# A change to a kernel

A Trainium2 kernel in Tile. Each change is traced through the code before it is run; then its result is given, and at the end why.

## The inputs

From the reference program:

~~~python
D_MODEL = 1024
BATCH = 1
SEQ = 256
DEPTH = 2
GRID_W = 64
CTX_LEN = 256
HEAD_DIM = 64
D_MIX = D_MODEL
LRU_WIDTH = D_MIX // 2
LRU_HEADS = LRU_WIDTH // HEAD_DIM
SC_WIDTH = D_MIX // 4
SC_GROUPS = SC_WIDTH // HEAD_DIM
CM_WIDTH = D_MIX // 4
CM_HEADS = CM_WIDTH // HEAD_DIM
CHUNK = 128
LRU_CONV = 4
LRU_CONV_LEFT = 2
SC_CONV = 3
SC_CONV_LEFT = 1
LRU_C = 8.0
D_FF = 2816
N_SUB = 3
EPS = 1e-6
D_IN = 2 * LRU_WIDTH + 3 * SC_WIDTH + 2 * CM_WIDTH
IN_OFFSETS = (LRU_WIDTH, 2 * LRU_WIDTH, 2 * LRU_WIDTH + SC_WIDTH, 2 * LRU_WIDTH + 2 * SC_WIDTH,
              2 * LRU_WIDTH + 3 * SC_WIDTH, 2 * LRU_WIDTH + 3 * SC_WIDTH + CM_WIDTH)
kernel_name = "hybrid_rglru_shortconv_chunkmlp_dit"
_first_inputs = setup_inputs
_narrow_inputs = setup_inputs
~~~

The reference program's inputs, by name, type and shape:

~~~text
x: float32 [1, 256, 1024]
c: float32 [1, 1024]
ctx: float32 [1, 256, 1024]
c_ctx: float32 [1024]
w_mod: float32 [2, 1024, 9216]
b_mod: float32 [2, 9216]
norm_pre: float32 [2, 3, 1024]
norm_post: float32 [2, 3, 1024]
ffn_w_in: float32 [2, 2, 1024, 5632]
ffn_w_out: float32 [2, 2, 2816, 1024]
w_mix_in: float32 [2, 1024, 2304]
w_mix_out: float32 [2, 1024, 1024]
lru_conv_w: float32 [2, 4, 512]
lru_conv_b: float32 [2, 512]
lru_w_r: float32 [2, 2, 8, 64, 64]
lru_b_r: float32 [2, 2, 512]
lru_w_i: float32 [2, 2, 8, 64, 64]
lru_b_i: float32 [2, 2, 512]
lru_lambda: float32 [2, 2, 512]
sc_conv_w: float32 [2, 3, 256]
sc_conv_b: float32 [2, 256]
cm_w_s: float32 [2, 4, 128, 128]
cm_b_s: float32 [2, 4, 128]
~~~

## The kernel

This version passes the check below.

~~~python
from contextlib import ExitStack
import concourse.bass as bass
import concourse.tile as tile
from concourse import mybir
from concourse._compat import with_exitstack
from concourse.masks import make_identity
F32 = mybir.dt.float32
F32R = mybir.dt.float32r
I32 = mybir.dt.int32
AF = mybir.ActivationFunctionType
OP = mybir.AluOpType
P = 128
D = 1024
KT = D // P
SEQ = 256
T = 2 * SEQ
DEPTH = 2
FF = 2816
NJ = FF // P
PARTS = (6, 8, 8)
JMAX = max(PARTS)
NPART = len(PARTS)
NMIX = 18
EPS = 1e-6
SEGS = ((0, SEQ), (SEQ, T))
GRID_W = 64
NT, NRAW, NSPL = 28, 4, 6
SKEW = 7
NTMP = 3
NSQ = 3
JACC = 'gvg'
FIRST = 2
LAG = (3.5, 4.0, 3.0)
MANUAL2 = {mybir.EngineType.PE, mybir.EngineType.DVE}
PRE = (1, 1, 0, 1, 0, 0, 0, 1, 2)
OUT_AT = ((0, 0), (0, 1), (1, 0), (1, 1), (2, 0), (3, 0), (4, 0), (5, 0))
LATE = ((0,), (1, 2, 3))
MANUAL = {mybir.EngineType.PE}
ORDER = ("C1 C0 u1 G0 C3 C2 D0 c0 x0 G1 S0 c1 G2 x1 D1 D2 G3 b0 g3 b1 S1 D3 v0 u0 m0 g2 S3 m1 S2",
         "c0 x0 C1 g3 C0 g2 C2 C3 G1 G0 D1 D0 u1 v0 G3 b0 m1 S0 c1 u0 S1 w0 x1 b1 w1 m0 G2 D2 p1 w2 w3 w4 w5 w6 w7 p2 p3 p4 p5 "
         "D3 S3 p6 S2 p0 p7")
PUMP = {(0, 0): (2, 2, 2), (0, 1): (0, 2, 1), (1, 0): (0, 2, 1)}
STEPS = ("x0 x1 x2 x3 q0 c0 a0 a1 a2 a3 t0 r0 u0 u1 y0 s0 w0 f0 w1 h0 u2 q1 *8 w2 r1 s1 *8 u3 f1 w3 h1 u4 w4 u5 w5 *3 "
         "q2 q3 r2 s2 f2 h2 *8 r3 s3 f3 h3 *8 d0 e0 z0 l0")
F_ACT = "vavavava"
MANUAL0 = {mybir.EngineType.SP, mybir.EngineType.PE, mybir.EngineType.DVE, mybir.EngineType.Activation}
_VECS = [
    ("norm_pre", DEPTH * 3 * KT), ("norm_post", DEPTH * 3 * KT), ("b_mod", DEPTH * 9 * KT),
    ("conv_w", DEPTH * 4 * 4), ("conv_b", DEPTH * 4), ("b_r", DEPTH * 2 * 4), ("b_i", DEPTH * 2 * 4),
    ("sc_w", DEPTH * 3 * 2), ("sc_b", DEPTH * 2), ("cvec", KT * 2),
]
_OFF, _n = {}, 0
for _name, _k in _VECS:
    _OFF[_name] = _n
    _n += _k
NVEC = _n
@with_exitstack
def backbone(ctx: ExitStack, tc: tile.TileContext, xT, vecs, crow, w_mod, w_in, w_out, w_mi, w_mo, w_lru, w_cm, b_cm, lam, out):
    nc = tc.nc
    ve, sc, gp, te = nc.vector, nc.scalar, nc.gpsimd, nc.tensor
    const = ctx.enter_context(tc.tile_pool(name="const", bufs=1))
    wp = ctx.enter_context(tc.tile_pool(name="wp", bufs=3))
    tp = ctx.enter_context(tc.tile_pool(name="tp", bufs=2))
    hp = ctx.enter_context(tc.tile_pool(name="hp", bufs=3))
    sp = ctx.enter_context(tc.tile_pool(name="sp", bufs=6))
    ps = ctx.enter_context(tc.tile_pool(name="ps", bufs=6, space=bass.MemoryType.PSUM))
    ps_st = ctx.enter_context(tc.tile_pool(name="ps_st", bufs=2, space=bass.MemoryType.PSUM))
    cnt = [0]
    def nm(s):
        cnt[0] += 1
        return f"{s}_{cnt[0]}"
    def tt_(dt=F32, shape=(P, T)):
        return tp.tile(list(shape), dt, tag="t", name=nm("t"), bufs=NT)
    def pbank():
        return ps.tile([P, 512], F32, tag="mm", name=nm("mm"))
    class Products:
        def __init__(self):
            self.clock, self.later, self.inside = 0.0, [], False
        def matmul(self, dst, lhsT, rhs, start, stop):
            te.matmul(dst, lhsT=lhsT, rhs=rhs, start=start, stop=stop)
            self.clock += max(rhs.free_size(), 64) * (4 if rhs.dtype == F32 else 1) / 2400
            while not self.inside and self.later and self.later[0][0] <= self.clock:
                self.next()
        def after(self, us, f):
            self.later.append((self.clock + us, f))
            self.later.sort(key=lambda e: e[0])
        def next(self):
            f = self.later.pop(0)[1]
            self.inside = True
            f()
            self.inside = False
    pe = Products()
    vec = const.tile([P, NVEC], F32, name="vec")
    nc.sync.dma_start(vec, vecs)
    x = const.tile([P, KT, T], F32, name="x")
    hh = const.tile([P, KT, T], F32R, name="hh")
    hl = const.tile([P, KT, T], F32R, name="hl")
    def V(name, i, n=1):
        o = _OFF[name] + i
        return vec[:, o:o + n]
    ident = const.tile([P, P], F32, name="ident")
    make_identity(nc, ident)
    power = const.tile([P, 4], F32, name="power")
    gp.memset(power, -0.5)
    ones = const.tile([P, P], F32, name="ones")
    ve.memset(ones, 1.0)
    zc = const.tile([P, SEQ + 2], F32, name="zc")
    zl = const.tile([P, SEQ // GRID_W, GRID_W + 2], F32, name="zl")
    gp.memset(zc, 0.0)
    gp.memset(zl, 0.0)
    wcm = const.tile([P, 4, P], F32, name="wcm")
    bcm = const.tile([P, 2, P], F32, name="bcm")
    nl = DEPTH * 8
    lamt = const.tile([P, nl], F32, name="lamt")
    lt = const.tile([P, 8, nl], F32, name="lt")
    euler = const.tile([P, nl], F32, name="euler")
    gp.memset(euler, 2.718281828459045)
    s4 = const.tile([P, nl], F32, name="s4")
    s8 = const.tile([P, nl], F32, name="s8")
    cs = const.tile([P, KT, 32], F32, name="cs")
    pick = const.tile([P, 2], F32, name="pick")
    cb = const.tile([P, 2, D], F32, name="cb")
    junk = const.tile([P, D], mybir.dt.bfloat16, name="junk")
    modv = [const.tile([P, 9, KT, 2], F32, name=f"modv{l}") for l in range(DEPTH)]
    def split(src, hi, lo, hi_eng=None):
        if hi_eng == "v":
            ve.tensor_copy(hi, src)
        else:
            sc.copy(hi, src)
        ve.tensor_tensor(lo, src, hi.bitcast(F32), op=OP.subtract)
    def load_split(src, shape, park=None):
        raw = wp.tile(shape, F32, tag="raw", name=nm("raw"), bufs=NRAW)
        nc.sync.dma_start(raw, src)
        if park is None:
            hi = wp.tile(shape, F32R, tag="hi", name=nm("hi"), bufs=NSPL)
            lo = wp.tile(shape, F32R, tag="lo", name=nm("lo"), bufs=NSPL)
        else:
            o = (P * park + SEQ) % T
            hi, lo = (t[:, :shape[1], o:o + P] for t in (hh, hl))
        h = shape[1] // 2
        for a, b in ((0, h), (h, shape[1])):
            split(raw[:, a:b], hi[:, a:b], lo[:, a:b])
        return hi, lo
    def mod_tile(l, v, m):
        raw = wp.tile([P, KT, P], F32, tag="raw", name=nm("raw"), bufs=NRAW)
        nc.sync.dma_start(raw, w_mod[l, v, m])
        for s in range(2):
            ve.scalar_tensor_tensor(junk, raw.rearrange("p k c -> p (k c)"), 1.0, cb[:, s],
                                    op0=OP.mult, op1=OP.mult, accum_out=modv[l][:, v, m, s:s + 1])
    def mod_finish(l, v, m0, m1, sums=None):
        n = m1 - m0
        part = modv[l][:, v, m0:m1, :]
        vb = lambda name, o: V(name, o + m0, n).unsqueeze(2).to_broadcast([P, n, 2])
        ve.tensor_tensor(part, part if sums is None else sums, vb("b_mod", (l * 9 + v) * KT), op=OP.add)
        i, kind = v // 3, v % 3
        if kind == 1:
            ve.scalar_tensor_tensor(part, part, 1.0, vb("norm_pre", (l * 3 + i) * KT), op0=OP.add, op1=OP.mult)
        elif kind == 2:
            ve.scalar_tensor_tensor(part, part, 0.5 if i != 1 else 1.0, vb("norm_post", (l * 3 + i) * KT),
                                    op0=OP.mult, op1=OP.mult)
    have = {(0, 0), (0, 1)}
    def mod_stream():
        for l in range(DEPTH):
            for v in range(9):
                if (l, v) in have:
                    continue
                for m in range(KT):
                    mod_tile(l, v, m)
                    if m == KT - 1:
                        mod_finish(l, v, 0, KT)
                        have.add((l, v))
                    yield
    stream = mod_stream()
    def pump(n=1):
        for _ in range(n):
            next(stream, None)
    def need(l, v):
        while (l, v) not in have:
            pump()
    def mcol(l, v, m, s):
        return modv[l][:, v, m, s:s + 1]
    def rsqrt(ms, n):
        v = sp.tile([P, n], F32, tag="rs", name=nm("rs"), bufs=4)
        gp.tensor_tensor(v, ms, power[:, :n], op=OP.pow)
        return v
    def diag(r):
        dg = sp.tile([P, 2, P], F32, tag="dg", name=nm("dg"), bufs=2)
        for tt in range(2):
            ve.tensor_scalar(dg[:, tt], ident, r[:, tt:tt + 1], None, op0=OP.mult)
        return dg
    def broadcast(dg):
        rb = ps_st.tile([P, SEQ], F32, tag="st", name=nm("rb"))
        pe.matmul(rb, lhsT=ones, rhs=dg.rearrange("p a b -> p (a b)"), start=True, stop=True)
        return rb
    def pre_norm(s, rb, l, i, m):
        a, b = SEGS[s]
        A, B = mcol(l, 3 * i + 1, m, s), mcol(l, 3 * i, m, s)
        tmp = hp.tile([P, SEQ], F32, tag="tmp", name=nm("tmp"), bufs=NTMP)
        ve.tensor_tensor(tmp, x[:, m, a:b], rb, op=OP.mult)
        sc.activation(hh[:, m, a:b], tmp, AF.Identity, scale=A, bias=B)
        sc.activation(tmp, tmp, AF.Identity, scale=A, bias=B)
        ve.tensor_tensor(hl[:, m, a:b], tmp, hh[:, m, a:b].bitcast(F32), op=OP.subtract)
    def post_norm(s, rb, y, l, i, m):
        a, b = SEGS[s]
        z = hp.tile([P, SEQ], F32, tag="tmp", name=nm("z"), bufs=NTMP)
        ve.tensor_tensor(z, y[m][:, a:b], rb, op=OP.mult)
        ve.scalar_tensor_tensor(x[:, m, a:b], z, mcol(l, 3 * i + 2, m, s), x[:, m, a:b], op0=OP.mult, op1=OP.add)
    def mm3(dst, wh, wl, mh, ml, ks):
        ops = [(wh(k), x(k)) for k in ks[:-1] for x in (mh, ml)] + [(wl(k), mh(k)) for k in ks[:-1]]
        k = ks[-1]
        ops += [(wh(k), mh(k)), (wh(k), ml(k)), (wl(k), mh(k))]
        for i, (w, x_) in enumerate(ops):
            pe.matmul(dst, lhsT=w, rhs=x_, start=(i == 0), stop=(i == len(ops) - 1))
    def col_mm(w, a, b):
        hi, lo = w
        p = pbank()
        mm3(p[:, :b - a], lambda k: hi[:, k, :], lambda k: lo[:, k, :],
            lambda k: hh[:, k, a:b], lambda k: hl[:, k, a:b], range(KT))
        return p
    def front(ws, plan, done):
        for a, b, us in plan:
            n = b - a
            per = 512 // n
            for s in (0, 1):
                while a <= SEGS[s][0] and SEGS[s][1] <= b and s not in fresh:
                    pe.next()
            aps = []
            for i in range(0, len(us), per):
                p = pbank()
                aps += [p[:, n * j:n * j + n] for j in range(min(per, len(us) - i))]
            for k in range(KT):
                for i, (u, p) in enumerate(zip(us, aps)):
                    hi, lo = ws[u]
                    first, last = i % per == 0, i % per == per - 1 or i == len(us) - 1
                    for j, (w, h) in enumerate(((hi, hh), (hi, hl), (lo, hh))):
                        pe.matmul(p, lhsT=w[:, k, :], rhs=h[:, k, a:b],
                                  start=(first and k == 0 and j == 0), stop=(last and k == KT - 1 and j == 2))
            done(us, aps, a, b)
    def out_phase(ms, load, ah, al, y, nk, ranges_of, on_y, part, nparts, npump=0):
        done = {}
        for m, a, b in ranges_of:
            if m not in done:
                done[m] = load(m)
            hi, lo = done[m]
            p = pbank()
            mm3(p[:, :b - a], lambda k: hi(k), lambda k: lo(k),
                lambda k: ah[k][:, a:b], lambda k: al[k][:, a:b], range(nk))
            if part == 0:
                sc.copy(y[m][:, a:b], p[:, :b - a])
            else:
                ve.tensor_tensor(y[m][:, a:b], y[m][:, a:b], p[:, :b - a], op=OP.add)
            if part == nparts - 1:
                on_y(m, a, b)
            if part < nparts - 1:
                pump(npump)
    def ranges(segs, skew, turn=False):
        if len(segs) == 1:
            return [(m, *SEGS[segs[0]]) for m in range(KT)]
        r = [(m, 0, T) for m in range(KT - skew)]
        for s in segs[::-1] if turn else segs:
            r += [(m, *SEGS[s]) for m in range(KT - skew, KT)]
        return r
    def parked(segs, m, turn=False):
        if len(segs) == 1:
            return m - 2 if 2 <= m < 6 else None
        i = m - (KT - SKEW) - 1
        return i + 2 * turn if i in (0, 1) else None
    msq = {}
    class Norms:
        def __init__(self, segs, y, l, i, nxt, last=False):
            self.segs, self.y, self.l, self.i, self.nxt = segs, y, l, i, nxt
            self.ready = False
        def start(self):
            l, i, nxt = self.l, self.i, self.nxt
            need(l, 3 * i + 2)
            if nxt:
                need(nxt[0], 3 * nxt[1])
                need(nxt[0], 3 * nxt[1] + 1)
            self.nq = 3 if nxt else 1
            self.acc = [tt_() for _ in range(self.nq)]
            self.n = {s: 0 for s in self.segs}
            self.ready = True
        def on_y(self, m, a, b):
            if not self.ready:
                self.start()
            for s in self.segs:
                if a <= SEGS[s][0] and SEGS[s][1] <= b:
                    self.add(s, m)
        def add(self, s, m):
            a, b = SEGS[s]
            y, G = self.y[m][:, a:b], mcol(self.l, 3 * self.i + 2, m, s)
            n = self.n[s]
            self.n[s] += 1
            acc = [t[:, a:b] for t in self.acc]
            q = acc if n == 0 else [hp.tile([P, SEQ], F32, tag="sq", name=nm("sq"), bufs=NSQ) for _ in acc]
            sc.activation(q[0], y, AF.Square)
            if self.nq > 1:
                sc.activation(q[1], y, AF.Square, scale=G)
                ve.scalar_tensor_tensor(q[2], y, G, x[:, m, a:b], op0=OP.mult, op1=OP.mult)
            if n:
                for c in range(self.nq):
                    (gp if JACC[c] == "g" else ve).tensor_tensor(acc[c], acc[c], q[c], op=OP.add)
            if n == KT - 1:
                pe.after(LAG[0], lambda: self.scales(s, acc))
        def scales(self, s, acc):
            st = ps_st.tile([P, self.nq, 2, 2], F32, tag="st", name=nm("st"))
            for c, t in enumerate(acc):
                for tt in range(2):
                    pe.matmul(st[:, c, tt], lhsT=t[:, tt * P:(tt + 1) * P], rhs=ones[:, 0:2],
                              start=c == 0 and tt == 0, stop=c == self.nq - 1 and tt == 1)
            w = sp.tile([P, 5, 2], F32, tag="ms", name=nm("ms"), bufs=4)
            ve.tensor_scalar(w[:, 0], st[:, 0, :, 0], 1.0 / D, EPS, op0=OP.mult, op1=OP.add)
            r1 = rsqrt(w[:, 0], 2)
            if self.nxt:
                ve.tensor_scalar(w[:, 1], st[:, 1, :, 0], 1.0 / D, None, op0=OP.mult)
                ve.tensor_scalar(w[:, 2], st[:, 2, :, 0], 2.0 / D, None, op0=OP.mult)
            dgs = [diag(r1)]
            if self.nxt:
                for u, v, o in ((w[:, 1], w[:, 2], w[:, 3]), (w[:, 3], msq[s], w[:, 4])):
                    for c in range(2):
                        ve.scalar_tensor_tensor(o[:, c:c + 1], u[:, c:c + 1], r1[:, c:c + 1], v[:, c:c + 1],
                                                op0=OP.mult, op1=OP.add)
                msq[s] = const.tile([P, 2], F32, name=nm("msq"))
                ve.tensor_scalar(msq[s], w[:, 4], EPS, None, op0=OP.max)
                dgs.append(diag(rsqrt(msq[s], 2)))
            pe.after(LAG[1], lambda: self.update(s, dgs))
        def update(self, s, dgs):
            rb = broadcast(dgs[0])
            for m in range(FIRST if self.nxt else KT):
                post_norm(s, rb, self.y, self.l, self.i, m)
                if not self.nxt:
                    a, b = SEGS[s]
                    nc.sync.dma_start(out[:, m], x[:, m, a:b])
            if self.nxt:
                pe.after(LAG[2], lambda: self.forward(s, rb, dgs[1]))
        def forward(self, s, rb, dg):
            rb2 = broadcast(dg)
            for m in range(KT):
                pre_norm(s, rb2, *self.nxt[:2], m)
                if m + FIRST < KT:
                    post_norm(s, rb, self.y, self.l, self.i, m + FIRST)
            fresh.add(s)
    fresh = set()
    ahead = []
    def ffn(l, f, segs, nxt, plan, skew_out, last=False, turn=False):
        i = 2 * f
        npump = PUMP.get((l, f), (0, 0, 0))
        lo_t, hi_t = SEGS[segs[0]][0], SEGS[segs[-1]][1]
        y = [tt_() for _ in range(KT)]
        norms = Norms(segs, y, l, i, nxt, last)
        for part in range(NPART):
            nj = PARTS[part]
            jb = sum(PARTS[:part])
            ah, al = [None] * nj, [None] * nj
            def evac(j, pg, pu, a, b):
                sg = hp.tile([P, T], F32, tag="sg", name=nm("sg"), bufs=2)
                sc.activation(sg[:, :b - a], pg[:, :b - a], AF.Silu)
                ve.tensor_tensor(sg[:, :b - a], sg[:, :b - a], pu[:, :b - a], op=OP.mult)
                if ah[j] is None:
                    ah[j], al[j] = tt_(F32R), tt_(F32R)
                split(sg[:, :b - a], ah[j][:, a:b], al[j][:, a:b])
            def load_in(j):
                return [ahead.pop(0) if ahead else load_split(w_in[l, f, 2 * (jb + j) + h], [P, KT, P]) for h in range(2)]
            j0 = 0
            if part == 0 and callable(plan):
                with tc.manual_schedule(engines=MANUAL0):
                    j0 = plan(evac)
                fresh.update(segs)
            elif part == 0:
                j0 = (max(u for _, _, us in plan for u in us) + 1) // 2
                def done(us, aps, a, b):
                    for i in range(0, len(us), 2):
                        evac(us[i] // 2, aps[i], aps[i + 1], a, b)
                front([w for j in range(j0) for w in load_in(j)], plan, done)
            fresh.clear()
            for j in range(j0, nj):
                evac(j, *[col_mm(w, lo_t, hi_t) for w in load_in(j)], lo_t, hi_t)
                if j < nj - 2:
                    pump(npump[min(part, 1)])
            def load(m):
                hi, lo = load_split(w_out[l, f, part, m][:, :nj], [P, nj, P],
                                    parked(segs, m, turn) if part == NPART - 1 and len(segs) == 2 else None)
                return (lambda k: hi[:, k, :]), (lambda k: lo[:, k, :])
            final = part == NPART - 1
            out_phase(range(KT), load, ah, al, y, nj, ranges(segs, skew_out if final else 0, turn),
                      norms.on_y, part, NPART, npump[2])
    def mixer_consts(l):
        nc.sync.dma_start(wcm, w_cm[l])
        for hpair in range(2):
            for par in range(2):
                row = b_cm[l, 2 * hpair + par]
                src = bass.AP(tensor=row.tensor, offset=row.offset, ap=[[0, 64], [1, P]])
                nc.sync.dma_start(bcm[64 * par:64 * par + 64, hpair, :], src)
    def mixer(l, segs, nxt, plan, skew_out, order_of, next_unit=None):
        a0, b0 = SEGS[segs[0]][0], SEGS[segs[-1]][1]
        n0 = b0 - a0
        if l:
            mixer_consts(l)
        def load_mi(j, shape=(P, KT, P)):
            return load_split(w_mi[l, j].rearrange("p (k c) -> p k c", c=shape[2]), list(shape))
        xp, gates = [], {}
        for c in range(4):
            t = tt_(shape=(P, 2, SEQ + 3))
            gp.memset(t[:, :, 0:2], 0.0)
            gp.memset(t[:, :, SEQ + 2:SEQ + 3], 0.0)
            xp.append(t)
        def done(us, aps, a, b):
            for u, p in zip(us, aps):
                if u < 4:
                    sc.copy(xp[u][:, a // SEQ, 2:2 + SEQ], p)
                else:
                    if u - 4 not in gates:
                        gates[u - 4] = tt_()
                    sc.activation(gates[u - 4][:, a:b], p, AF.Gelu_apprx_tanh)
        n_front = max(u for _, _, us in plan for u in us) + 1
        first = dict(g=4, c=10, x=12, b=8, u=14)
        rest = []
        for part in order_of.split():
            if part == "v0":
                rest += [16, 17]
            elif part[0] in first:
                j = first[part[0]] + int(part[1])
                rest += [j] * (j >= n_front)
        units = [lambda j=j: load_mi(j, (P, 4, 256) if j >= 16 else (P, KT, P)) for j in list(range(n_front)) + rest]
        if len(segs) == 2:
            units += [lambda m=m: load_split(w_mo[l, m], [P, KT, P], parked(segs, m)) for m in range(KT)]
        queue = []
        def unit(ahead=2):
            while units and len(queue) <= ahead:
                queue.append(units.pop(0)())
            return queue.pop(0)
        front([unit(n_front - 1) for _ in range(n_front)], plan, done)
        fresh.clear()
        oh, ol = [None] * 8, [None] * 8
        def put(k, t):
            if len(segs) == 1:
                oh[k] = t
                return
            oh[k], ol[k] = tt_(F32R), tt_(F32R)
            split(t[:, a0:b0], oh[k][:, a0:b0], ol[k][:, a0:b0])
        def gate(c):
            if c not in gates:
                p = col_mm(unit(), a0, b0)
                gates[c] = tt_()
                sc.activation(gates[c][:, a0:b0], p[:, :n0], AF.Gelu_apprx_tanh)
        def conv(c):
            xc = tt_()
            o = xc.rearrange("p (s t) -> p s t", s=2)
            cw = lambda k: V("conv_w", (l * 4 + k) * 4 + c)
            sc.activation(o, xp[c][:, :, 0:SEQ], AF.Identity, scale=cw(0), bias=V("conv_b", l * 4 + c))
            for k in range(1, 4):
                ve.scalar_tensor_tensor(o, xp[c][:, :, k:k + SEQ], cw(k), o, op0=OP.mult, op1=OP.add)
            return xc
        xcs, rs, ix, es = {}, {}, {}, {}
        heads = [(c, d, (l * 2 + d) * 4 + c) for c in range(4) for d in range(2)]
        def lru_conv(c):
            xcs[c] = conv(c)
        def lru_gates(c):
            wbd = tp.tile([P, 4, P], F32, tag="wbd", name=nm("wbd"))
            nc.sync.dma_start(wbd, w_lru[l, c])
            for c, d, b in heads[2 * c:2 * c + 2]:
                pr = pbank()
                pe.matmul(pr, lhsT=wbd[:, 2 * d, :], rhs=xcs[c], start=True, stop=True)
                r = rs[c, d] = tt_()
                sc.activation(r, pr, AF.Sigmoid, bias=V("b_r", b))
                pi = pbank()
                pe.matmul(pi, lhsT=wbd[:, 2 * d + 1, :], rhs=xcs[c], start=True, stop=True)
                i = ix[c, d] = tt_()
                sc.activation(i, pi, AF.Sigmoid, bias=V("b_i", b))
                ve.tensor_tensor(i, i, xcs[c], op=OP.mult)
        def lru_decay(c):
            for c, d, b in heads[2 * c:2 * c + 2]:
                e, r = tt_(), rs[c, d]
                sc.activation(e, r, AF.Exp, scale=s8[:, b:b + 1])
                sc.activation(r, r, AF.Tanh, scale=s4[:, b:b + 1])
                ve.scalar_tensor_tensor(e, e, 1.0, r, op0=OP.add, op1=OP.mult)
                ve.scalar_tensor_tensor(r, e, 2.0, e, op0=OP.subtract, op1=OP.mult)
                ve.tensor_scalar(e, e, -1.0, 1.0, op0=OP.mult, op1=OP.add)
                es[c, d] = e
        def lru_scan(c):
            for c, d, _ in heads[2 * c:2 * c + 2]:
                e, h, b = es[c, d], rs[c, d], ix[c, d]
                sc.activation(h, h, AF.Sqrt, scale=-1.0)
                ve.tensor_tensor(b, b, h, op=OP.mult)
                if d == 0:
                    ve.tensor_tensor_scan(h, e, b, 0.0, op0=OP.mult, op1=OP.add)
                else:
                    r1, r2 = slice(SEQ - 1, None, -1), slice(T - 1, SEQ - 1, -1)
                    ve.tensor_tensor_scan(h[:, r1], e[:, r1], b[:, r1], 0.0, op0=OP.mult, op1=OP.add)
                    ve.tensor_tensor_scan(h[:, r2], e[:, r2], b[:, r2], h[:, 0:1], op0=OP.mult, op1=OP.add)
            h = rs[c, 1]
            ve.tensor_tensor(h[:, a0:b0], h[:, a0:b0], rs[c, 0][:, a0:b0], op=OP.add)
            ve.tensor_tensor(h[:, a0:b0], h[:, a0:b0], gates[c][:, a0:b0], op=OP.mult)
            put(c, h)
        sc_o, sc_p = {}, {}
        def short_c(q):
            p = col_mm(unit(), a0, b0)
            sc_o[q] = tt_()
            sc.copy(sc_o[q][:, a0:b0], p[:, :n0])
        def short_x(q):
            px = col_mm(unit(), a0, b0)
            o = sc_o[q]
            sw = lambda k: V("sc_w", (l * 3 + k) * 2 + q)
            for s in segs:
                a, b = SEGS[s]
                if s == 0:
                    ve.tensor_tensor(zc[:, 1:1 + SEQ], o[:, a:b], px[:, a - a0:b - a0], op=OP.mult)
                    zi = lambda k: zc[:, k:k + SEQ]
                    oo = o[:, a:b]
                else:
                    r4 = lambda t: t.rearrange("p (r w) -> p r w", w=GRID_W)
                    ve.tensor_tensor(zl[:, :, 1:1 + GRID_W], r4(o[:, a:b]), r4(px[:, a - a0:b - a0]), op=OP.mult)
                    zi = lambda k: zl[:, :, k:k + GRID_W]
                    oo = r4(o[:, a:b])
                ve.tensor_scalar(oo, zi(0), sw(0), V("sc_b", l * 2 + q), op0=OP.mult, op1=OP.add)
                for k in range(1, 3):
                    ve.scalar_tensor_tensor(oo, zi(k), sw(k), oo, op0=OP.mult, op1=OP.add)
        def short_b(q):
            o = sc_o[q]
            p = col_mm(unit(), a0, b0)
            ve.tensor_tensor(o[:, a0:b0], o[:, a0:b0], p[:, :n0], op=OP.mult)
            put(4 + q, o)
        vs = {}
        def chunk_v():
            wv = [unit(), unit()]
            for tt in range(a0 // P, b0 // P):
                tok = slice(tt * P, tt * P + P)
                p = pbank()
                mm3(p[:, :256], lambda k: hh[:, k, tok], lambda k: hl[:, k, tok],
                    lambda k: wv[k // 4][0][:, k % 4, :], lambda k: wv[k // 4][1][:, k % 4, :], range(KT))
                if tt % 2 == 0:
                    vt = tt_()
                vs[tt] = vt[:, (tt % 2) * 256:(tt % 2) * 256 + 256]
                sc.activation(vs[tt], p[:, :256], AF.Gelu_apprx_tanh)
        us = {}
        def chunk_u(q):
            p = col_mm(unit(), a0, b0)
            us[q] = tt_()
            sc.activation(us[q][:, a0:b0], p[:, :n0], AF.Gelu_apprx_tanh)
        def chunk_mix(q):
            pm = pbank()
            for tt in vs:
                for par in range(2):
                    hd = 2 * q + par
                    pe.matmul(pm[64 * par:64 * par + 64, tt * P - a0:(tt + 1) * P - a0],
                              lhsT=vs[tt][:, hd * 64:hd * 64 + 64], rhs=wcm[:, hd, :], start=True, stop=True)
            o = tt_()
            r3 = lambda t: t.rearrange("p (n c) -> p n c", c=P)
            ve.tensor_tensor(r3(o[:, a0:b0]), r3(pm[:, :n0]),
                             bcm[:, q, :].unsqueeze(1).to_broadcast([P, n0 // P, P]), op=OP.add)
            ve.tensor_tensor(o[:, a0:b0], o[:, a0:b0], us[q][:, a0:b0], op=OP.mult)
            put(6 + q, o)
        wo, banks = [], {}
        def out_load(m):
            wo.append(wp.tile([P, KT, P], F32, tag=("hi", "lo")[m % 2], name=nm("wo"), bufs=NSPL))
            nc.sync.dma_start(wo[m], w_mo[l, m])
        def out_bank(m):
            i, o = OUT_AT[m]
            return banks[i][:, o * n0:o * n0 + n0]
        def out_mm(m, ks):
            i, o = OUT_AT[m]
            for k in ks:
                first = i not in banks
                if first:
                    banks[i] = pbank()
                pe.matmul(out_bank(m), lhsT=wo[m][:, k, :], rhs=oh[k][:, a0:b0], start=first,
                          stop=(k == LATE[1][-1] and (m + 1 == KT or OUT_AT[m + 1][0] > i)))
        def out_part(k):
            for m in range(KT):
                out_mm(m, (k,))
        parts = dict(w=out_load, p=lambda m: out_mm(m, (4, 5, 6, 7)), g=gate, c=short_c, x=short_x, b=short_b, v=lambda _: chunk_v(), u=chunk_u, m=chunk_mix,
                     C=lru_conv, G=lru_gates, D=lru_decay, S=lru_scan)
        def issue():
            for part in order_of.split():
                parts[part[0]](int(part[1]))
        if len(segs) == 2:
            with tc.manual_schedule(engines=MANUAL):
                issue()
            norms = Norms(segs, None, l, 1, nxt)
            order = [4, 5, 6, 7, 0, 1, 2, 3]
            y = norms.y = [tt_() for _ in range(KT)]
            def load(m):
                hi, lo = unit()
                return (lambda k: hi[:, order[k], :]), (lambda k: lo[:, order[k], :])
            out_phase(range(KT), load, [oh[k] for k in order], [ol[k] for k in order], y, KT,
                      ranges(segs, skew_out), norms.on_y, 0, 1)
            return
        s, = segs
        need(l, 5)
        need(nxt[0], 3 * nxt[1])
        need(nxt[0], 3 * nxt[1] + 1)
        with tc.manual_schedule(engines=MANUAL):
            issue()
            for k in LATE[0]:
                out_part(k)
        with tc.manual_schedule(engines=MANUAL2):
            yg = [tt_() for _ in range(KT // 2)]
            acc = [tt_() for _ in range(2)]
            st = ps_st.tile([P, 3, 2, 2], F32, tag="st", name=nm("st"))
            todo = []
            def sums(q, t, first=False, last=False):
                for tt in range(2):
                    pe_mm(st[:, q, tt], lhsT=t[:, tt * P:(tt + 1) * P], rhs=ones[:, 0:2],
                          start=first and tt == 0, stop=last and tt == 1)
            pe_mm = pe.matmul
            def tile_sums(m):
                p, g = out_bank(m), yg[m // 2][:, m % 2 * n0:m % 2 * n0 + n0]
                sc.activation(g, p, AF.Identity, scale=mcol(l, 5, m, s))
                if m == 0:
                    q = [t[:, :n0] for t in acc]
                else:
                    t = tt_()
                    q = [t[:, :n0], t[:, n0:]]
                sc.activation(q[0], p, AF.Square)
                sc.activation(q[1], g, AF.Square)
                c = hp.tile([P, n0], F32, tag="tmp", name=nm("c"), bufs=NTMP)
                ve.tensor_tensor(c, g, x[:, m, a0:b0], op=OP.mult)
                if 0 < m:
                    (gp if m < 6 else ve).tensor_tensor(acc[0][:, :n0], acc[0][:, :n0], q[0], op=OP.add)
                    ve.tensor_tensor(acc[1][:, :n0], acc[1][:, :n0], q[1], op=OP.add)
                if m < 6:
                    todo.append((m, 2, c, m == 0))
                elif m == 6:
                    acc.append(c)
                else:
                    ve.tensor_tensor(c, c, acc[2], op=OP.add)
                    todo.extend([(m, 2, c), (m, 0, acc[0]), (m, 1, acc[1], False, True)])
            def issue_sums(upto):
                while todo and todo[0][0] <= upto:
                    sums(*todo.pop(0)[1:])
            for m in range(KT):
                out_mm(m, LATE[1])
                issue_sums(m - 2)
                if m % 2 and OUT_AT[m][1]:
                    tile_sums(m - 1)
                    tile_sums(m)
                elif m + 1 == KT or OUT_AT[m + 1][0] > OUT_AT[m][0]:
                    tile_sums(m)
                for _ in range(PRE[m]):
                    ahead.append(next_unit(len(ahead)))
            issue_sums(KT)
            ms = sp.tile([P, 4, 2], F32, tag="joint", name=nm("joint"), bufs=1)
            ve.tensor_scalar(ms[:, 0], st[:, 0, :, 0], 1.0 / D, EPS, op0=OP.mult, op1=OP.add)
            ve.tensor_scalar(ms[:, 1], st[:, 1, :, 0], 1.0 / D, None, op0=OP.mult)
            ve.tensor_scalar(ms[:, 2], st[:, 2, :, 0], 2.0 / D, None, op0=OP.mult)
            r = rsqrt(ms[:, 0], 2)
            rb = broadcast(diag(r))
            for u, v, w in ((ms[:, 1], ms[:, 2], ms[:, 3]), (ms[:, 3], msq[s], ms[:, 1])):
                for c in range(2):
                    ve.scalar_tensor_tensor(w[:, c:c + 1], u[:, c:c + 1], r[:, c:c + 1], v[:, c:c + 1], op0=OP.mult, op1=OP.add)
            ve.tensor_scalar(ms[:, 1], ms[:, 1], EPS, None, op0=OP.max)
            r2 = rsqrt(ms[:, 1], 2)
            rb2 = broadcast(diag(r2))
            rest = list(range(KT))
            def update(n):
                for _ in range(n):
                    if rest:
                        m = rest.pop(0)
                        z = hp.tile([P, n0], F32, tag="tmp", name=nm("z"), bufs=NTMP)
                        ve.tensor_tensor(z, yg[m // 2][:, m % 2 * n0:m % 2 * n0 + n0], rb, op=OP.mult)
                        ve.tensor_tensor(x[:, m, a0:b0], x[:, m, a0:b0], z, op=OP.add)
            update(2)
            for m in range(KT):
                pre_norm(s, rb2, *nxt[:2], m)
                update(1)
            fresh.add(s)
            ahead.extend(next_unit(len(ahead)) for _ in range(PRE[KT]))
    quarter = {}
    def quarter_load(q):
        raws = []
        for k in range(KT):
            raws.append(tt_())
            src = w_mod[0, k // 4, 2 * q + k // 2 % 2].rearrange("p k c -> p (k c)")
            nc.sync.dma_start(raws[k], src[:, 512 * (k % 2):512 * (k % 2) + 512])
        quarter[q] = raws, ps_st.tile([P, 512], F32, tag="st", name=nm("mod"))
    def quarter_rows(q, k0):
        raws, p = quarter[q]
        for k in range(k0, k0 + 4):
            g = 32 * (k % 4)
            pe.matmul(p[g:g + 32, :], lhsT=cs[:, k, :], rhs=raws[k], start=k < 4, stop=k >= 4)
    def quarter_end(q):
        rows = tt_()
        sc.copy(rows, quarter[q][1])
        pc = ps_st.tile([P, 2, 2, 2], F32, tag="st", name=nm("pc"))
        for v in range(2):
            for m in range(2):
                o = 256 * (1 - v) + P * m
                pe.matmul(pc[:, v, m], lhsT=rows[:, o:o + P], rhs=pick, start=v == 0 and m == 0, stop=v == 1 and m == 1)
        for v in range(2):
            mod_finish(0, v, 2 * q, 2 * q + 2, pc[:, v])
    def halves_load(v, m):
        raws = []
        for h in range(2):
            raws.append(tt_())
            nc.sync.dma_start(raws[h], w_mod[0, v, m].rearrange("p k c -> p (k c)")[:, 512 * h:512 * h + 512])
        return raws
    def halves_sum(v, m, raws):
        sums = sp.tile([P, 2, 2], F32, tag="sums", name=nm("sums"), bufs=2)
        for h in range(2):
            for s in range(2):
                ve.scalar_tensor_tensor(junk[:, 0:512], raws[h], 1.0, cb[:, s, 512 * h:512 * h + 512],
                                        op0=OP.mult, op1=OP.mult, accum_out=sums[:, h, s:s + 1])
        part = modv[0][:, v, m, :]
        ve.scalar_tensor_tensor(part, sums[:, 0], V("b_mod", v * KT + m), sums[:, 1], op0=OP.add, op1=OP.add)
        if v == 1:
            ve.tensor_scalar(part, part, 1.0, V("norm_pre", m), op0=OP.add, op1=OP.mult)
    def conditioning():
        gp.memset(cs, 0.0)
        sc.activation(cs[:, :, 0:2], V("cvec", 0, 2 * KT).rearrange("p (k s) -> p k s", s=2), AF.Silu)
        for c in range(2):
            ve.reduce_sum(pick[:, c:c + 1], ident.rearrange("p (g c) -> p c g", g=4)[:, c, :], axis=mybir.AxisListType.X)
    def decays():
        ve.tensor_scalar(lt[:, 0], lamt, -1.0, None, op0=OP.mult)
        ve.tensor_tensor(lt[:, 1], lamt, lt[:, 0], op=OP.min)
        gp.tensor_tensor(lt[:, 2], euler, lt[:, 1], op=OP.pow)
        ve.tensor_scalar(lt[:, 3], lt[:, 2], 2.0, None, op0=OP.add)
        ve.reciprocal(lt[:, 4], lt[:, 3])
        ve.tensor_tensor(lt[:, 3], lt[:, 2], lt[:, 4], op=OP.mult)
        ve.tensor_tensor(lt[:, 4], lt[:, 3], lt[:, 3], op=OP.mult)
        ve.tensor_scalar(lt[:, 5], lt[:, 4], 1.0 / 15.0, None, op0=OP.mult)
        for k in (13, 11, 9, 7, 5, 3):
            ve.scalar_tensor_tensor(lt[:, 5], lt[:, 5], 1.0 / k, lt[:, 4], op0=OP.add, op1=OP.mult)
        ve.scalar_tensor_tensor(lt[:, 5], lt[:, 5], 1.0, lt[:, 3], op0=OP.add, op1=OP.mult)
        ve.tensor_scalar(lt[:, 6], lt[:, 0], 0.0, None, op0=OP.max)
        ve.scalar_tensor_tensor(lt[:, 6], lt[:, 5], 2.0, lt[:, 6], op0=OP.mult, op1=OP.add)
        ve.tensor_scalar(s4, lt[:, 6], 4.0, None, op0=OP.mult)
        ve.tensor_scalar(s8, lt[:, 6], -8.0, None, op0=OP.mult)
    def first_units(evac):
        got, bank = {}, {}
        units = 1 + max(int(e[1]) for e in STEPS.split() if e[0] == "u")
        todo = [(k, u) for k in range(KT) for u in range(units)]
        acc, rb = tt_(), tt_()
        def product(k, u):
            if k == 0:
                bank[u] = pbank()
            hi, lo = got["w%d" % u]
            for j, (w, h) in enumerate(((hi, hh), (hi, hl), (lo, hh))):
                pe.matmul(bank[u], lhsT=w[:, k, :], rhs=h[:, k, :], start=(k == 0 and j == 0), stop=(k == KT - 1 and j == 2))
        def squares(m):
            if m == 0:
                sc.activation(acc, x[:, m], AF.Square)
            else:
                sq = tt_()
                sc.activation(sq, x[:, m], AF.Square)
                ve.tensor_tensor(acc, acc, sq, op=OP.add)
        dgs = []
        def statistics():
            st = ps_st.tile([P, 4, 2], F32, tag="st", name=nm("st"))
            for tt in range(4):
                pe.matmul(st[:, tt, :], lhsT=acc[:, tt * P:(tt + 1) * P], rhs=ones[:, 0:2], start=tt == 0, stop=tt == 3)
            ms0 = const.tile([P, 4], F32, name="ms0")
            ve.tensor_scalar(ms0, st[:, :, 0], 1.0 / D, EPS, op0=OP.mult, op1=OP.add)
            r = rsqrt(ms0, 4)
            for s in range(2):
                msq[s] = ms0[:, 2 * s:2 * s + 2]
                dgs.append(diag(r[:, 2 * s:2 * s + 2]))
        def scales():
            p = ps_st.tile([P, T], F32, tag="st", name=nm("rb"))
            for s in range(2):
                pe.matmul(p[:, SEGS[s][0]:SEGS[s][1]], lhsT=ones, rhs=dgs[s].rearrange("p a b -> p (a b)"), start=s == 0, stop=s == 1)
            sc.copy(rb, p)
        def first_h(ms):
            tmps = {m: hp.tile([P, T], F32, tag="sg", name=nm("tmp"), bufs=2) for m in ms}
            for m in ms:
                ve.tensor_tensor(tmps[m], x[:, m], rb, op=OP.mult)
            for m in ms:
                for s in range(2):
                    a, b = SEGS[s]
                    A, B = mcol(0, 1, m, s), mcol(0, 0, m, s)
                    sc.activation(hh[:, m, a:b], tmps[m][:, a:b], AF.Identity, scale=A, bias=B)
                    if F_ACT[m] == "a":
                        sc.activation(tmps[m][:, a:b], tmps[m][:, a:b], AF.Identity, scale=A, bias=B)
                    else:
                        ve.tensor_scalar(tmps[m][:, a:b], tmps[m][:, a:b], A, B, op0=OP.mult, op1=OP.add)
            for m in ms:
                ve.tensor_tensor(hl[:, m], tmps[m], hh[:, m].bitcast(F32), op=OP.subtract)
        raws = {}
        for what in STEPS.split():
            c, n = what[0], int(what[1])
            got[what] = True
            if c == "x":
                nc.sync.dma_start(x[:, 2 * n:2 * n + 2], xT[:, 2 * n:2 * n + 2])
            elif c == "a":
                for m in (2 * n, 2 * n + 1):
                    squares(m)
            elif c == "t":
                statistics()
            elif c == "y":
                scales()
            elif c == "c":
                conditioning()
            elif c == "d":
                for s in range(2):
                    row = crow[:, s]
                    nc.sync.dma_start(cb[:, s], bass.AP(tensor=row.tensor, offset=row.offset, ap=[[0, P], [1, D]]))
            elif c == "e":
                for s in range(2):
                    sc.activation(cb[:, s], cb[:, s], AF.Silu)
            elif c == "u":
                raws[what] = wp.tile([P, KT, P], F32, tag="raw", name=nm("raw"), bufs=NRAW)
                nc.sync.dma_start(raws[what], w_in[0, 0, n])
            elif c == "w":
                got[what] = [wp.tile([P, KT, P], F32R, tag=t, name=nm(t), bufs=NSPL) for t in ("hi", "lo")]
                for a in (0, 4):
                    split(raws["u%d" % n][:, a:a + 4], *(t[:, a:a + 4] for t in got[what]))
            elif c == "q":
                quarter_load(n)
            elif c == "r":
                quarter_rows(n, 0)
            elif c == "s":
                quarter_rows(n, 4)
            elif c == "f":
                quarter_end(n)
            elif c in "vb":
                raws[what] = halves_load("bv".index(c), n)
            elif c in "VB":
                halves_sum("BV".index(c), n, raws[what.lower()])
            elif c == "h":
                first_h((2 * n, 2 * n + 1))
            elif c == "z":
                mixer_consts(0)
                nc.sync.dma_start(lamt, lam)
            elif c == "l":
                decays()
            else:
                for k, u in list(todo):
                    if k < n and "h%d" % (k // 2) in got and "w%d" % u in got and (k - 1, u) not in todo:
                        todo.remove((k, u))
                        product(k, u)
        assert not todo
        for j in range(units // 2):
            evac(j, bank[2 * j], bank[2 * j + 1], 0, T)
        return units // 2
    both, lat = (0, 1), (1,)
    staged = [(*SEGS[s], us) for s in both for us in ([0, 1, 2, 3], [4, 5])]
    ffn(0, 0, both, (0, 1, both), first_units, SKEW)
    mixer(0, both, (0, 2, both), staged, SKEW, ORDER[0])
    ffn(0, 1, both, (1, 0, both), staged, SKEW)
    ffn(1, 0, both, (1, 1, both), staged, SKEW, turn=True)
    mixer(1, lat, (1, 2, lat), staged[2:] + staged[:1], 0, ORDER[1],
          lambda j: load_split(w_in[1, 1, j], [P, KT, P]))
    ffn(1, 1, lat, None, [(*SEGS[1], [0, 1, 2, 3])], 0, last=True)
    while pe.later:
        pe.next()
def _cols(a, n):
    import numpy as np
    a = np.asarray(a)
    return np.moveaxis(a.reshape(*a.shape[:-1], n, P), -1, 0).reshape(P, -1)
def _layout(i):
    import numpy as np
    i = {k: np.asarray(v) for k, v in i.items()}
    L = DEPTH
    parts = {
        "norm_pre": _cols(i["norm_pre"], KT), "norm_post": _cols(i["norm_post"], KT),
        "b_mod": _cols(i["b_mod"], 9 * KT), "conv_w": _cols(i["lru_conv_w"], 4), "conv_b": _cols(i["lru_conv_b"], 4),
        "b_r": _cols(i["lru_b_r"], 4), "b_i": _cols(i["lru_b_i"], 4),
        "sc_w": _cols(i["sc_conv_w"], 2), "sc_b": _cols(i["sc_conv_b"], 2),
        "cvec": np.stack([i["c_ctx"].reshape(KT, P).T, i["c"].reshape(KT, P).T], axis=-1).reshape(P, -1),
    }
    vecs = np.concatenate([parts[n] for n, _ in _VECS], axis=1)
    tok = np.concatenate([i["ctx"][0], i["x"][0]], axis=0)
    xT = tok.T.reshape(KT, P, T).transpose(1, 0, 2)
    crow = np.stack([i["c_ctx"], i["c"][0]])[None]
    wm = i["w_mod"].reshape(L, D, 9, KT, P)
    w_mod = np.ascontiguousarray(wm.transpose(0, 2, 3, 4, 1)).reshape(L, 9, KT, P, D)
    for q in (int(e[1]) for e in STEPS.split() if e[0] == "q"):
        rows = wm[0, :, 1::-1, 2 * q:2 * q + 2].reshape(2, 2, 2, P, 512).transpose(0, 1, 3, 2, 4)
        w_mod[0, :2, 2 * q:2 * q + 2] = rows.reshape(2, 2, P, D)
    w_mod = w_mod.reshape(L, 9, KT, P, KT, P)
    w_in = i["ffn_w_in"].reshape(L, 2, KT, P, 2, NJ, P).transpose(0, 1, 5, 4, 3, 2, 6).reshape(L, 2, 2 * NJ, P, KT, P)
    wo = i["ffn_w_out"].reshape(L, 2, NJ, P, KT, P).transpose(0, 1, 4, 3, 2, 5)
    w_out = np.zeros((L, 2, NPART, KT, P, JMAX, P), wo.dtype)
    for p, n in enumerate(PARTS):
        w_out[:, :, p, :, :, :n] = wo[:, :, :, :, sum(PARTS[:p]):sum(PARTS[:p]) + n]
    w_mi = np.ascontiguousarray(i["w_mix_in"].reshape(L, KT, P, NMIX, P).transpose(0, 3, 2, 1, 4)).reshape(L, NMIX, P, D)
    w_mi[:, 16:] = i["w_mix_in"][:, :, 16 * P:].reshape(L, 2, 4, P, 256).transpose(0, 1, 3, 2, 4).reshape(L, 2, P, D)
    w_mo = i["w_mix_out"].reshape(L, KT, P, KT, P).transpose(0, 3, 2, 1, 4)
    ri = np.stack([i["lru_w_r"], i["lru_w_i"]], axis=2).reshape(L, 4, 4, 2, 64, 64)
    w_lru = np.zeros((L, 4, 2, 64, 4, 2, 64), ri.dtype)
    for par in range(2):
        w_lru[:, :, par, :, :, par] = ri[:, :, :, par].transpose(0, 2, 3, 1, 4)
    w_lru = w_lru.reshape(L, 4, P, 4, P)
    w_cm = i["cm_w_s"].transpose(0, 3, 1, 2)
    return dict(xT=xT, vecs=vecs, crow=crow, w_mod=w_mod, w_in=w_in, w_out=w_out, w_mi=w_mi, w_mo=w_mo, w_lru=w_lru, w_cm=w_cm,
                b_cm=i["cm_b_s"], lam=_cols(i["lru_lambda"], 4))
def kernel(**inputs):
    import numpy as np
    import concourse.bacc as bacc
    from concourse.bass_utils import run_bass_kernel_spmd
    nc = bacc.Bacc("TRN2", target_bir_lowering=False, num_devices=1)
    arrays, args = {}, []
    for name, a in _layout(inputs).items():
        a = np.ascontiguousarray(a)
        arrays[f"in_{name}"] = a
        args.append(nc.dram_tensor(f"in_{name}", a.shape, mybir.dt.from_np(a.dtype), kind="ExternalInput").ap())
    o = nc.dram_tensor("out_0", (P, KT, SEQ), F32, kind="ExternalOutput").ap()
    with tile.TileContext(nc) as tc:
        backbone(tc, *args, o)
    r = run_bass_kernel_spmd(nc, [arrays], core_ids=[0])
    got = r.results[0]["out_0"]
    return got.transpose(2, 1, 0).reshape(1, SEQ, D)
~~~

## The check

Each version is built for the chip and then run in the instruction-level simulator with its race detector on. The run must end, and the outputs must be finite and agree with the reference within bounds. A version can fail by a data race, a semaphore race, a deadlock, NaN or inf, wrong values, a read of memory that it has not written, or a refusal by the build. The simulator fills memory that was never written with NaN and refuses most reads of bytes that still belong to an earlier tile. Tile gives a tile its slot at its first write; tiles of one tag take their slots in the order in which the code first writes them, while other ready work may be reordered; a deadlock over slots is found when the kernel is built.

## Change 1, to the kernel above

~~~diff
--- before.py
+++ after.py
@@ -40,8 +40,8 @@
          "c0 x0 C1 g3 C0 g2 C2 C3 G1 G0 D1 D0 u1 v0 G3 b0 m1 S0 c1 u0 S1 w0 x1 b1 w1 m0 G2 D2 p1 w2 w3 w4 w5 w6 w7 p2 p3 p4 p5 "
          "D3 S3 p6 S2 p0 p7")
 PUMP = {(0, 0): (2, 2, 2), (0, 1): (0, 2, 1), (1, 0): (0, 2, 1)}
-STEPS = ("x0 x1 x2 x3 q0 c0 a0 a1 a2 a3 t0 r0 u0 u1 y0 s0 w0 f0 w1 h0 u2 q1 *8 w2 r1 s1 *8 u3 f1 w3 h1 u4 w4 u5 w5 *3 "
-         "q2 q3 r2 s2 f2 h2 *8 r3 s3 f3 h3 *8 d0 e0 z0 l0")
+STEPS = ("x1 x3 a1 x0 x2 u1 a3 u0 c0 a0 q0 q1 a2 w0 t0 r0 w1 y0 s0 f0 u2 u4 u3 r1 h0 q2 s1 u5 *2 w2 *2 w4 f1 *2 w3 *2 h1 "
+         "r2 s2 *3 q3 f2 *4 r3 w5 h2 d0 z0 s3 *2 f3 e0 h3 *3 l0 *8")
 F_ACT = "vavavava"
 MANUAL0 = {mybir.EngineType.SP, mybir.EngineType.PE, mybir.EngineType.DVE, mybir.EngineType.Activation}
 _VECS = [
@@ -737,13 +737,14 @@
             for j, (w, h) in enumerate(((hi, hh), (hi, hl), (lo, hh))):
                 pe.matmul(bank[u], lhsT=w[:, k, :], rhs=h[:, k, :], start=(k == 0 and j == 0), stop=(k == KT - 1 and j == 2))
         def squares(m):
-            if m == 0:
+            if not summed:
                 sc.activation(acc, x[:, m], AF.Square)
             else:
                 sq = tt_()
                 sc.activation(sq, x[:, m], AF.Square)
                 ve.tensor_tensor(acc, acc, sq, op=OP.add)
-        dgs = []
+            summed.append(m)
+        summed, dgs = [], []
         def statistics():
             st = ps_st.tile([P, 4, 2], F32, tag="st", name=nm("st"))
             for tt in range(4):
~~~

### Trace

1. Hunk by hunk.
   - `STEPS` is reordered. It touches the SP loads of `x`, `raw` and `t` tiles, the splits into `hi`/`lo`, the PSUM `st` and `mm` tiles, `cs`, `pick`, `cb`, `wcm`, `bcm`, `lamt`, and the order of the first unit products.
   - `squares` now tests `not summed` instead of `m == 0`, then appends `m`. It touches `acc`.
   - `summed, dgs = [], []` replaces `dgs = []`.

2. Is the new name bound before use? `squares` is a closure. The assignment runs in `first_units` before the `for what in STEPS.split()` loop calls it. Each step still parses as a letter plus a digit, `*2` and `*3` included.

3. Who first writes `acc`? The order is a1, a3, a0, a2. At a1, m=2 finds `summed` empty, so `sc.activation(acc, x[:, 2])` initialises it. m=3 takes a `sq` tile and adds. m=6, 7, 0, 1, 4, 5 follow, which makes eight squares. x1, x3, x0 and x2 each stand before their a step, and t0 follows a2, so the sum is complete. Keeping `m == 0` would have read `acc` unwritten at m=3; the new test closes that.

4. Quarter dependencies. c0 writes `cs` and `pick` before r0 and f0. q0 precedes r0, s0, f0; q1 precedes r1, s1, f1; q2 precedes r2, s2, f2; q3 precedes r3, s3, f3. Each h follows its f: h0 after f0 and y0, h1 after f1, h2 after f2, h3 after f3. `mcol` and `rb` are therefore written. `_layout` reads the set of q digits, still 0 to 3, so the host layout is unchanged.

5. Can the `raw` tag (4 slots) jam? Loads go u1, u0, u2, u4, u3, u5. The first four fill the slots. w0 and w1 precede u2 in the text and release two slots, for u3 and u5. SP waits for splits that depend on the loads of u0 and u1 and on earlier steps, already issued. After u5 exactly four are live: u2, u4, u3, u5. `hi` and `lo` have 6 slots each for six units.

6. Can the `t` tag (28) jam, now that q1 comes early? At q1 `acc` plus 16 raws make 17, with the square tiles passing through. a2 adds two short-lived ones. y0 adds `rb`; r0 and s0 free eight; f0 has `rows`. At q2 the live set is q1's 8, q2's 8, `rb` and perhaps `rows`: 18. Even if q0's eight lingered, the total would be 26. q3 comes after s1 and s2, so both older sets have had their last reads issued. There is room.

7. PSUM `st`, two slots, first writes in order: `st` (t0), mod0 (r0), `rb` bank (y0), pc (f0), mod1 (r1), pc (f1), mod2 (r2), pc (f2), mod3 (r3), pc (f3). y0 needs the statistics slot, freed by the `ms0` read in t0. f0's pc takes the slot left by `sc.copy(rb, p)`. mod1 takes mod0's slot, freed by the `rows` copy. f1 needs a second slot, free once f0's pc is read by `mod_finish`. q1's early `tile()` call takes no slot; r1's matmul does. Only one mod tile is open at a time.

8. Does a group lose its bits? mod0's r0 starts four quadrants and s0 accumulates. y0's matmuls lie between them, in another bank. The Trainium skill's PSUM page limits a `first_mm` clear to the bank and quadrants written, so mod0 survives.

9. Product steps by hand. First `*2`: h0, w0, w1 present, giving k=0,1 for units 0 and 1. After w2: unit 2; after w4 and f1: unit 4; after w3: unit 3. `*3` after h1: k=2 for units 0 to 4. `*4`: k=3. `*2` after w5: unit 5, k=0,1. `*3`: unit 5, k=2. `*8`, with h3 and w5 present: everything left. `todo` ends empty. For each unit k rises from 0, so `start` is issued first and `stop` last. Six `mm` banks hold six units, each in its own bank.

10. Tail. d0 precedes e0, and `mod_tile` reads `cb` later. z0 loads `lamt` before l0. Moving z0 ahead of s3 touches no shared bytes. `sg` has two slots, and each `first_h` takes two whose last reads were issued by the preceding h; `evac` follows h3.

11. Weighing: every read has an earlier writer, and each slot wait points backward in program order on the manually ordered engines. Only the rounding of the sum of squares moves. The riskiest access is `acc` at its first add, closed by `if not summed`. The forecast is a pass.

Verdict before the run: it passes the check (chance of passing: 93 in 100).

### Result

The version passed the check.

## Why change 1 passed

A near version read memory that it had not written, or went out of bounds:

~~~text
RuntimeError: Attempt to read data for sbuf tensor t_9_118 (id: 36) accessed memory that's uninitialized
~~~

From that version to this one:

~~~diff
--- before.py
+++ after.py
@@ -738,5 +738,5 @@
                 pe.matmul(bank[u], lhsT=w[:, k, :], rhs=h[:, k, :], start=(k == 0 and j == 0), stop=(k == KT - 1 and j == 2))
         def squares(m):
-            if m == 0:
+            if not summed:
                 sc.activation(acc, x[:, m], AF.Square)
             else:
@@ -744,5 +744,6 @@
                 sc.activation(sq, x[:, m], AF.Square)
                 ve.tensor_tensor(acc, acc, sq, op=OP.add)
-        dgs = []
+            summed.append(m)
+        summed, dgs = [], []
         def statistics():
             st = ps_st.tile([P, 4, 2], F32, tag="st", name=nm("st"))
~~~

It holds because `summed` decides which square initialises `acc`. The first `a` step of the new `STEPS` is `a1`, after `x1 x3`, so the first call is `squares(2)`. `if not summed:` is true there, and `sc.activation(acc, x[:, m], AF.Square)` writes all of `acc`. `summed.append(m)` then sends m=3, 6, 7, 0, 1, 4, 5 down the adding branch, and `t0` stands after `a2`, the last of the four.

The near version has the same order with `if m == 0:`. Its first call takes the else branch, and `ve.tensor_tensor(acc, acc, sq, op=OP.add)` reads `acc` before any write. The message fits: `ffn` draws eight `y` tiles through `nm`, so the ninth name, `t_9`, is `acc` in `acc, rb = tt_(), tt_()`. Past that stop, m=0 would have overwritten the squares of m=2, 3, 6 and 7 (not run).

The old order began the squares with `a0`, which protected `m == 0` there. The rule, a tile must be written before it is read, comes from the check and the message. The remaining reordering keeps each loader before its user, and the `raw`, `t` and `st` slots are released by earlier steps.

On a chip. No chip run of this version is shown, and a pass in the simulator leaves that open.

The trace in hindsight. The forecast was right, and step 3 decided it by following the order a1, a3, a0, a2 into `if not summed`. One detail there is false: "would have read `acc` unwritten at m=3". With `m == 0` kept, the first call is m=2, which already takes the else branch, so the read falls at m=2. The counts recomputed in steps 5, 6, 7 and 9 hold: four live `raw` tiles, 18 or at most 26 `t` tiles of 28, one open quarter bank, and an empty `todo`. The result settles the doubts about slots in steps 5 to 7 for the build and the simulator only.

To carry over. When steps that feed an accumulator are reordered, check that the initialising write goes with whichever call now comes first, not with a fixed index, and that the reader still follows the last add.
